# A change to a kernel

A Trainium2 kernel in raw Bass. Each change is traced through the code before it is run; then its result is given, and at the end why.

## The inputs

From the reference program:

~~~python
D_MODEL = 1024
BATCH = 1
SEQ = 1024
DEPTH = 1
CHUNK = 64
Q_BLOCK = 128
ATTN_WIDTH = D_MODEL // 2
POOL_WIDTH = D_MODEL - ATTN_WIDTH
DIFF_HEAD_DIM = 64
N_ATTN_HEADS = ATTN_WIDTH // (2 * DIFF_HEAD_DIM)
POOL_WINDOWS = (2, 4, 8, 16)
N_POOL_GROUPS = len(POOL_WINDOWS)
POOL_GROUP = POOL_WIDTH // N_POOL_GROUPS
IN_COLS = 3 * ATTN_WIDTH + POOL_WIDTH
N_BUCKETS = 32
MAX_DISTANCE = 128
N_EXPERTS = 32
TOP_K = 4
D_FF = D_MODEL
SWIGLU_LIMIT = 7.0
SWIGLU_ALPHA = 1.702
EXPERT_BLOCK = 128
DEEPNORM_ALPHA = (2.0 * DEPTH) ** 0.25
DEEPNORM_BETA = (8.0 * DEPTH) ** -0.25
LN_EPS = 1e-5
kernel_name = "hybrid_diffattn_pool_moe_deepnorm_adaln"
_drawn_inputs = setup_inputs
def setup_inputs(seed: int = 0) -> dict:
    key = jax.random.key(seed)
    ks = jax.random.split(key, 26)
    f32 = jnp.float32
    nrm = lambda k, shape, s: jax.random.normal(k, shape, f32) * s
    D, L, E, H = D_MODEL, DEPTH, N_EXPERTS, N_ATTN_HEADS
    return {
        "x": nrm(ks[0], (BATCH, SEQ, D), 1.0),
        "c": nrm(ks[1], (BATCH, D), 1.0),
        "w_ada": nrm(ks[2], (L, D, 6 * D), 0.5 * D ** -0.5),
        "b_ada": nrm(ks[3], (L, 6 * D), 0.01),
        "w_in": nrm(ks[4], (L, D, IN_COLS), D ** -0.5),
        "lambda_q1": nrm(ks[5], (L, DIFF_HEAD_DIM), 0.1),
        "lambda_k1": nrm(ks[6], (L, DIFF_HEAD_DIM), 0.1),
        "lambda_q2": nrm(ks[7], (L, DIFF_HEAD_DIM), 0.1),
        "lambda_k2": nrm(ks[8], (L, DIFF_HEAD_DIM), 0.1),
        "subln_g": 1.0 + nrm(ks[9], (L, 2 * DIFF_HEAD_DIM), 0.1),
        "rel_bias": nrm(ks[10], (N_BUCKETS, H), 0.5),
        "w_pool": nrm(ks[11], (L, N_POOL_GROUPS, POOL_GROUP, POOL_GROUP), POOL_GROUP ** -0.5),
        "b_pool": nrm(ks[12], (L, N_POOL_GROUPS, POOL_GROUP), 0.01),
        "pool_scale": 1.0 + nrm(ks[13], (L, POOL_WIDTH), 0.1),
        "w_out": nrm(ks[14], (L, D, D), D ** -0.5 * DEEPNORM_BETA),
        "ln1_g": 1.0 + nrm(ks[15], (L, D), 0.1),
        "ln1_b": nrm(ks[16], (L, D), 0.01),
        "w_router": nrm(ks[17], (L, D, E), D ** -0.5),
        "b_router": nrm(ks[18], (L, E), 0.01),
        "w_gate_up": nrm(ks[19], (L, E, D, 2 * D_FF), D ** -0.5),
        "b_gate_up": nrm(ks[20], (L, E, 2 * D_FF), 0.01),
        "w_down": nrm(ks[21], (L, E, D_FF, D), D_FF ** -0.5 * DEEPNORM_BETA),
        "b_down": nrm(ks[22], (L, E, D), 0.01),
        "ln2_g": 1.0 + nrm(ks[23], (L, D), 0.1),
        "ln2_b": nrm(ks[24], (L, D), 0.01),
    }
def setup_inputs(seed=0):
    import zlib
    import numpy as np
    out = dict(_drawn_inputs(seed))
    spreads = {}
    factors = {'b_ada': 6.403,
     'lambda_q1': 200.0,
     'lambda_k1': 8.0,
     'lambda_q2': 8.0,
     'lambda_k2': 8.0,
     'subln_g': 5.283,
     'rel_bias': 4.17,
     'b_pool': 8.0,
     'pool_scale': 5.219,
     'ln1_b': 4.928,
     'b_router': 25.421,
     'b_gate_up': 54.578,
     'b_down': 39.984,
     'ln2_b': 5.711}
    for name, (base, spread) in spreads.items():
        noise = np.random.default_rng([zlib.crc32(name.encode()), seed]).standard_normal(out[name].shape)
        drawn = base * np.exp(spread * noise) if base else spread * noise
        out[name] = __import__('jax').numpy.asarray(drawn.astype(out[name].dtype))
    for name, factor in factors.items():
        out[name] = (out[name] * factor).astype(out[name].dtype)
    return out
~~~

## The kernel

This version passes the check below. Parts that the changes do not touch are left out, as marked.

~~~python
from contextlib import ExitStack
import concourse.bass as bass
from concourse import mybir
ALU = mybir.AluOpType
ACT = mybir.ActivationFunctionType
F32 = mybir.dt.float32
BF16 = mybir.dt.bfloat16
I32 = mybir.dt.int32
U32 = mybir.dt.uint32
AX = mybir.AxisListType.X
P = 128
D = 1024
S = 1024
KT = D // P
TT = S // P
HEADS = 4
HD = 64
WINDOWS = (2, 4, 8, 16)
PAD = max(WINDOWS)
E = 32
TOPK = 4
SLOTS = 1024
GROUP = 384
WIDTHS = tuple(range(P, GROUP + 1, 32))
MAX_GROUPS = 42
X_PER_BANK = {1: 4, 2: 2, 3: 1}
STEPS_HEAD = 56
GT = 48
CHUNK = 8 * 512
ALPHA = 2.0 ** 0.25
EPS = 1e-5
FIN_POOL = (1, 3, 5, 7)
LIMIT = 7.0
SIG = 1.702
LAM_INIT = 0.2
MASKED = -1.0e30
NEAR = 2 * P
REL = 3 * P
def build(nc, x, cols_in, rows_in, lnrows, rel_bias, bucket_hot, w_ada, w_head, w_u, w_pool,
          w_out, w_router, w_gu, w_dn, b_moe, out):
    bias_dram = nc.dram_tensor("bias_dram", [HEADS, REL], F32, kind="Internal").ap()
    h2_dram = nc.dram_tensor("h2_dram", [2 * S, D], F32, kind="Internal").ap()
    acc_dram = nc.dram_tensor("acc_dram", [2 * S, D], F32, kind="Internal").ap()
    slot_dram = nc.dram_tensor("slot_dram", [E * SLOTS + P, 2], I32, kind="Internal").ap()
    with ExitStack() as ctx:
        def sb(name, shape, dt=F32):
            return ctx.enter_context(nc.sbuf_tensor(name, shape, dt))
        def sem(name):
            return ctx.enter_context(nc.semaphore(name))
        ring = sb("ring", [P, 6, CHUNK])
        xarea = sb("xarea", [P, TT * D])
        harea = sb("harea", [P, KT * S])
        rows = sb("rows", [P, 5, D])
# ... lines 54 to 56 left out
        vecs = sb("vecs", [P, E + 4 * HD])
        ident = sb("ident", [P, P])
        tri = sb("tri", [P, P], BF16)
        ones = sb("ones", [P, P], BF16)
# ... lines 61 to 78 left out
        top = sb("top", [P, TT, 8])
        topi = sb("topi", [P, TT, 8], U32)
        topf = sb("topf", [P, TT, TOPK])
        gsum = sb("gsum", [P, 3, TT])
        gate = sb("gate", [P, TT, TOPK])
        iote = sb("iote", [P, 2, E])
        maskb = sb("maskb", [P, TT, E], BF16)
        dest = sb("dest", [P, TT * TOPK])
        desti = sb("desti", [P, TT * TOPK], I32)
        entry = sb("entry", [P, TT, TOPK, 2], I32)
        tokid = sb("tokid", [P, TT], I32)
# ... lines 90 to 95 left out
        ps = ctx.enter_context(nc.psum_tensor("ps", [P, 8, 512], F32))
        def bank(b, n=1):
            return ps[:, b:b + n, :].rearrange("p b n -> p (b n)")
        X = xarea[:].rearrange("p (t d) -> p t d", t=TT)
# ... lines 100 to 115 left out
        silu_wide = ubuf[:].rearrange("p i n -> p (i n)")[:, 0:KT * P].rearrange("p (k m) -> p k m", k=KT)
        silu_early = harea[:, 0:KT * P].rearrange("p (k m) -> p k m", k=KT)
        wout = [ring[:, i, :].rearrange("p (k n) -> p k n", k=KT) for i in range(2)]
        oall = rows[:, 0:4, :].rearrange("p a n -> p (a n)").rearrange("p (q h e) -> p q h e", q=TT, h=HEADS)
        tmp = ring[:, 2:4, :].rearrange("p a n -> p (a n)").rearrange("p (i d) -> p i d", i=8)
        r1, x1, ax, xn, h2 = (tmp[:, i, :] for i in range(5))
        h2T = tmp[:, 5, :].rearrange("p (k s) -> p k s", k=KT)
        hotk = rows[:, 0, :].rearrange("p (j e) -> p j e", e=E)
        logits = rows[:, 2, 0:TT * E].rearrange("p (t e) -> p t e", e=E)
        mask = rows[:, 2, TT * E:2 * TT * E].rearrange("p (t e) -> p t e", e=E)
        hotr = rows[:, 1, :].rearrange("p (j e) -> p j e", e=E)
        slotpat = near[:].rearrange("p h n -> p (h n)").bitcast(I32)
        xg = xarea[:, 0:3 * D].rearrange("p (b d) -> p b d", b=3)
        ysb = xarea[:, 3 * D:6 * D].rearrange("p (b d) -> p b d", b=3)
        xT = harea[:, 0:KT * GROUP].rearrange("p (k n) -> p k n", k=KT)
        actT = harea[:, KT * GROUP:2 * KT * GROUP].rearrange("p (k n) -> p k n", k=KT)
        yT = harea[:, 6144:6144 + 2 * GROUP].rearrange("p (i n) -> p i n", i=2)
        et = xarea[:, 6 * D:6 * D + 4 * GROUP].rearrange("p (i n) -> p i n", i=4)
# ... lines 134 to 149 left out
        consts = sem("consts")
        pool_step = sem("pool_step")
        dve_step = sem("dve_step")
# ... lines 153 to 199 left out
        h2_ready = sem("h2_ready")
        ax_stored = sem("ax_stored")
        h2_stored = sem("h2_stored")
        h2T_psum = sem("h2T_psum")
        h2T_ready = sem("h2T_ready")
        log_psum = sem("log_psum")
        log_ready = sem("log_ready")
        gexp_in = sem("gexp_in")
        gexp_ready = sem("gexp_ready")
        mask_ready = sem("mask_ready")
        rank_psum = sem("rank_psum")
        entry_ready = sem("entry_ready")
        zero_ready = sem("zero_ready")
        pads_stored = sem("pads_stored")
# ... lines 214 to 257 left out
        def _(sp):
# ... lines 259 to 265 left out
            sp.dma_start(hot, bucket_hot).then_inc(small_loaded, 16)
            sp.dma_start(vecs[:], rows_in.partition_broadcast(P)).then_inc(small_loaded, 16)
            sp.dma_start(wpool[:], w_pool).then_inc(small_loaded, 16)
            sp.dma_start(wrout[:], w_router).then_inc(small_loaded, 16)
# ... lines 270 to 287 left out
            def load_ada(i):
                if i >= 2:
                    sp.wait_ge(row_psum, i - 1)
                sp.dma_start(ring[:, 2 + i % 2, :], w_ada[4 + i]).then_inc(ada_loaded[2 + i % 2], 16)
            for i in range(4):
                load_ada(i)
            sp.wait_ge(oT_psum, TT)
            sp.dma_start(rows[:], lnrows[0:5].partition_broadcast(P)).then_inc(rows_loaded, 16)
            for i in range(4, 8):
                load_ada(i)
# ... lines 298 to 310 left out
            with sp.Fori(0, MAX_GROUPS) as g:
                w = sp.value_load(gtab[0:1, bass.ds(g, 1)], min_val=0, max_val=4 * GROUP + 3)
                e = sp.value_load(gtab[0:1, bass.ds(g + 3 * GT, 1)], min_val=0, max_val=E - 1)
                with sp.If(w > 0):
                    for c in range(6):
# ... lines 316 to 322 left out
                        sp.dma_start(ring[:, c, :],
                                     (w_gu[bass.ds(e, 1), c] if c < 4 else w_dn[bass.ds(e, 1), c - 4])
                                     .rearrange("a p n -> (a p) n")).then_inc(w_loaded[c], 16)
            sp.dma_start(rows[:, 3:5, :], lnrows[5:7].partition_broadcast(P)).then_inc(rows_loaded, 16)
            sp.wait_ge(experts_done, 1)
            for i in range(TT // 2):
# ... lines 329 to 336 left out
        def _(pool):
            step = [0]
            def link(ins):
                step[0] += 1
                ins.then_inc(pool_step, 1)
                pool.wait_ge(pool_step, step[0])
            link(pool.memset(ident[:], 0.0))
            pool.affine_select(out=ident[:], in_=ident[:], compare_op=ALU.not_equal, fill=1.0, base=0,
                               pattern=[[-1, P]], channel_multiplier=1).then_inc(consts, 1)
            pool.memset(ones[:], 1.0).then_inc(consts, 1)
            link(pool.memset(code_in[:], 0))
            link(pool.memset(flip, 0.0))
            pool.affine_select(out=flip, in_=flip, compare_op=ALU.not_equal, fill=1.0, base=1 - P,
                               pattern=[[1, P]], channel_multiplier=1).then_inc(consts, 1)
            link(pool.memset(tri[:], 1.0))
            pool.affine_select(out=tri[:], in_=tri[:], compare_op=ALU.is_gt, fill=0.0, base=0,
                               pattern=[[1, P]], channel_multiplier=-1).then_inc(consts, 1)
            pool.iota(iote[:, 0, :], [[1, E]], base=0, channel_multiplier=0, allow_small_or_imprecise_dtypes=True).then_inc(consts, 1)
            pool.iota(iote[:, 1, :], [[SLOTS, E]], base=0, channel_multiplier=0, allow_small_or_imprecise_dtypes=True).then_inc(consts, 1)
            pool.iota(cnt16[:, 0, :], [[1, PAD]], base=1, channel_multiplier=0, allow_small_or_imprecise_dtypes=True).then_inc(consts, 1)
            pool.iota(tokid[:], [[P, TT]], base=0, channel_multiplier=1).then_inc(consts, 1)
            pool.iota(iog[:], [[1, GT]], base=0, channel_multiplier=0, allow_small_or_imprecise_dtypes=True).then_inc(consts, 1)
            pool.wait_ge(on_ready, 1)
            pool.iota(slotpat[:, 512:768], [[1, 256]], base=0, channel_multiplier=256).then_inc(pat_step, 1)
# ... lines 361 to 366 left out
                        pool.wait_ge(row_ready, 6)
                    pool.wait_ge(xn_ready, n + 1)
                    pool.tensor_tensor(xn, xn, gain, ALU.mult).then_inc(xg_ready, 1)
            pool.wait_ge(slots_cleared, 16)
            pool.wait_ge(entry_ready, 1)
            for j in range(TT * TOPK):
                pool.indirect_dma_start(out=slot_dram, out_offset=bass.IndirectOffsetOnAxis(ap=desti[:, j:j + 1], axis=0),
                                        in_=entry[:, j // TOPK, j % TOPK, :], in_offset=None,
                                        bounds_check=E * SLOTS - 1, oob_is_err=True).then_inc(slots_written, 16)
            pool.wait_ge(slots_written, 16 * TT * TOPK)
            pool.wait_ge(pads_stored, 16 * 8)
            pool.wait_ge(ax_stored, 16 * TT)
            pool.wait_ge(h2_stored, 16 * TT)
            pool.wait_ge(groups_ready, 1)
            def absorb():
                pool.sem_inc(pool_waited, 1)
            def gather(n, blocks, row, total):
                pool.dma_start(code_in[:, 0:blocks, :],
                               slot_dram[bass.ds(row, blocks * P), :].rearrange("(b p) c -> p b c", p=P)).then_inc(codes_loaded, 16)
                pool.wait_ge(codes_loaded, 16 * n + 16)
                pool.wait_ge(xt_psum, 8 * n + 8)
                absorb()
                for b in range(blocks):
                    pool.indirect_dma_start(out=xg[:, b, :], out_offset=None, in_=h2_dram,
                                            in_offset=bass.IndirectOffsetOnAxis(ap=code_in[:, b, 0:1], axis=0),
                                            bounds_check=2 * S - 1, oob_is_err=True).then_inc(gathered, 16)
                pool.wait_ge(gathered, 16 * total)
                pool.sem_inc(x_here, 1)
# ... lines 395 to 437 left out
            for t in FIN_POOL:
                pool.wait_ge(fn_ready, t + 1)
                pool.tensor_tensor(fin[:, t, :], fin[:, t, :], rows[:, 3, :], ALU.mult).then_inc(fg_ready, 1)
        @block.tensor
        def _(pe):
            mm = nc.tensor.matmul
            tr = nc.tensor.transpose
            def ada_cols(w, bank0, wide):
                for ct in range(4):
                    for k in range(KT):
                        last = mm(ps[:, bank0, ct * P:(ct + 1) * P], w[:, k, ct * P:(ct + 1) * P], wide[:, k, :],
                                  start=(k == 0), stop=(k == KT - 1))
                return last
# ... lines 451 to 454 left out
            pe.wait_ge(small_loaded, 80)
            mm(ps[0:HEADS, 7, 0:REL], relb[:], hot, start=True, stop=True).then_inc(brow_psum, 1)
            pe.wait_ge(consts, 3)
            for hf in range(2):
                pe.wait_ge(xh_ready, 4 * hf + 4)
# ... lines 460 to 473 left out
            def pool_map(g):
                pe.wait_ge(pooled_ready, g + 1)
                if g:
                    pe.wait_ge(pool_out, g)
                for hf in range(2):
                    last = mm(ps[:, 4 + hf, :], wpool[:, g, :], ubuf[:, 2, PAD + hf * 512:PAD + hf * 512 + 512], start=True, stop=True)
                last.then_inc(pool_psum, 1)
# ... lines 481 to 510 left out
                def scores(q):
                    kend = (q + 1) * P
                    for m in range(2):
                        if q:
                            pe.wait_ge(p_ready, 16 * h + 16 + 2 * (q - 1) + m + 1)
                        for c in range(0, kend, 512):
                            n = min(512, kend - c)
                            last = mm(ps[:, 2 * m + c // 512, 0:n], qT[m * HD:(m + 1) * HD, q * P:(q + 1) * P],
                                      kT[m * HD:(m + 1) * HD, c:c + n], start=True, stop=True)
                        last.then_inc(s_psum, 1)
                def values(q):
                    pe.wait_ge(a_ready, TT * h + q + 1)
                    for c in range(q + 1):
                        last = tr(ps[:, 4 + c // 4, (c % 4) * P:(c % 4 + 1) * P], pr[:, q % 2, 0, c * P:(c + 1) * P], ident[:])
                    last.then_inc(at_psum, 1)
                    pe.wait_ge(at_ready, TT * h + TT + q + 1)
                    pe.wait_ge(o_ready, TT * h + q + 1)
                    for c in range(q + 1):
                        last = mm(ps[:, 6, 0:P], aT[:, c * P:(c + 1) * P], vv[:, c * P:(c + 1) * P], start=(c == 0), stop=(c == q))
                    last.then_inc(o_psum, 1)
# ... lines 531 to 535 left out
            def ada_rows(i):
                pe.wait_ge(ada_loaded[2 + i % 2], 16 * (i // 2 + 2))
                if i >= 4:
                    pe.wait_ge(row_ready, i - 3)
                for k in range(KT):
                    last = mm(ps[:, i % 4, :], silu_wide[:, k, :], adac[2 + i % 2][:, k, :], start=(k == 0), stop=(k == KT - 1))
                last.then_inc(row_psum, 1)
# ... lines 543 to 561 left out
            def router(t):
                pe.wait_ge(h2_ready, t + 1)
                if t:
                    pe.wait_ge(h2T_ready, 2 * t)
                for k in range(KT):
                    last = tr(ps[:, 4 + k // 4, (k % 4) * P:(k % 4 + 1) * P], h2[:, k * P:(k + 1) * P], ident[:])
                    if k % 4 == 3:
                        last.then_inc(h2T_psum, 1)
                pe.wait_ge(h2T_ready, 2 * t + 2)
                for k in range(KT):
                    last = mm(ps[:, 6, t * E:(t + 1) * E], h2T[:, k, :], wrout[:, k, :], start=(k == 0), stop=(k == KT - 1))
                last.then_inc(log_psum, 1)
            for t in range(TT):
                if t >= 2:
                    pe.wait_ge(mix_read, t - 1)
                for hf in range(2):
                    for k in range(KT):
                        last = mm(ps[:, 2 * (t % 2) + hf, :], mixT[:, k, t * P:(t + 1) * P], wout[hf][:, k, :],
                                  start=(k == 0), stop=(k == KT - 1))
                last.then_inc(mix_psum, 1)
                if t:
                    if t == 1:
                        pe.wait_ge(mod_ready, 2)
                    router(t - 1)
            router(TT - 1)
            pe.wait_ge(mask_ready, 1)
            pe.wait_ge(consts, 9)
            for t in range(TT):
                for u in range(t + 1):
                    mm(ps[:, 7, t * E:(t + 1) * E], tri[:] if u == t else ones[:], maskb[:, u, :], start=(u == 0), stop=(u == t))
            for u in range(TT):
                last = mm(ps[:, 7, TT * E:TT * E + E], ones[:], maskb[:, u, :], start=(u == 0), stop=(u == TT - 1))
            last.then_inc(rank_psum, 1)
            def turn_x(n, blocks, w=0):
                pe.wait_ge(x_here, n + 1)
                per = X_PER_BANK[blocks]
# ... lines 598 to 611 left out
            def gate_up(g, w):
                pe.wait_ge(xt_ready, 8 * g + 8)
                for j in range(KT):
                    c, o = j // 2, (j % 2) * P
                    if j % 2 == 0:
                        pe.wait_ge(w_loaded[c], 16 * g + 16)
                    pe.wait_ge(gu_read, 8 * g + j + 1)
                    for half, b in ((0, 0), (256, 1)):
                        for k in range(KT):
                            last = mm(ps[:, 2 * (j % 2) + b, 0:w], wslot[c][:, k, half + o:half + o + P], xT[:, k, 0:w],
                                      start=(k == 0), stop=(k == KT - 1))
                    last.then_inc(gu_psum, 1)
            def down_product(g, w, d):
                if d == 0:
                    pe.wait_ge(act_ready, 8 * g + 16)
                if d % 4 == 0:
                    pe.wait_ge(w_loaded[4 + d // 4], 16 * g + 16)
                pe.wait_ge(yT_ready, 8 * g + 8 + d - 1)
                for k in range(KT):
                    last = mm(ps[:, 4 + d % 2, 0:w], wslot[4 + d // 4][:, k, (d % 4) * P:(d % 4 + 1) * P], actT[:, k, 0:w],
                              start=(k == 0), stop=(k == KT - 1))
                last.then_inc(dn_psum, 1)
            def down(g, w):
                blocks = (w + P - 1) // P
                def turn_y(d):
                    pe.wait_ge(yT_ready, 8 * g + 8 + d + 1)
                    if d < 2:
                        pe.wait_ge(xt_ready, 8 * g + 16)
                    else:
                        pe.wait_ge(y_ready, 8 * g + 16 + d - 1)
                    for b in range(blocks):
                        last = tr(ps[:, 6 + d % 2, b * P:(b + 1) * P], yT[:, d % 2, b * P:(b + 1) * P], ident[:])
                    last.then_inc(yt_psum, 1)
                turn_y(0)
                for d in range(2, KT):
                    down_product(g, w, d)
                    turn_y(d - 1)
                pe.reg_load(key_reg, gtab[0:1, bass.ds(g + 1, 1)])
                turn_y(KT - 1)
            pe.wait_ge(entry_ready, 1)
            pe.sem_inc(gu_psum, 8)
            pe.sem_inc(dn_psum, 8)
            pe.wait_ge(groups_ready, 1)
            nb0 = pe.value_load(gtab[0:1, 5 * GT:5 * GT + 1], min_val=0, max_val=3)
            for blocks in (1, 2, 3):
                with pe.If(nb0 == blocks):
# ... lines 658 to 680 left out
        def _(act):
            A = nc.scalar.activation
            act.wait_ge(cols_loaded, 16)
            A(silu[:, 1, :], cols[:, 0:KT], ACT.Sigmoid).then_inc(sig_ready, 1)
            def root(n):
                act.wait_ge(var_ready, n + 1)
                A(ln[:, 1:2], ln[:, 0:1], ACT.Sqrt).then_inc(root_ready, 1)
# ... lines 688 to 696 left out
            act.wait_ge(lam_prod, 1)
            A(lam[:, 2:4], lam[:, 0:2], ACT.Exp).then_inc(lam_ready, 1)
            act.sem_inc(p_ready, 16)
            act.sem_inc(at_ready, TT)
# ... lines 701 to 706 left out
                def probs(q):
                    kend = (q + 1) * P
                    for m in range(2):
                        act.wait_ge(max_ready, 2 * (TT * h + q) + m + 1)
                        if m == 0:
                            act.wait_ge(at_psum, TT * h + q + 1)
                        A(pr[:, q % 2, m, 0:kend], bank(2 * m, 2)[:, 0:kend], ACT.Exp, bias=sm[:, m, 1:2],
                          accum_out=sm[:, m, 2:3]).then_inc(p_ready, 1)
                def evac(q):
                    act.wait_ge(at_psum, TT * h + q + 1 + 2)
                    A(aT[:, 0:(q + 1) * P], bank(4, 2)[:, 0:(q + 1) * P], ACT.Copy).then_inc(at_ready, 1)
                probs(0)
                for q in range(TT):
                    evac(q)
                    if q + 1 < TT:
                        probs(q + 1)
            act.wait_ge(ss_ready, 1)
            A(ss[:, 1, :], ss[:, 0, :], ACT.Sqrt).then_inc(root_ready, 1)
            for t in range(TT):
                root(TT + 2 * t)
                act.wait_ge(norm_ready, TT + 2 * t + 1)
                if t:
                    act.wait_ge(h2_ready, t)
                A(xn, r1, ACT.Identity, bias=ln[:, 3:4], scale=ln[:, 2:3]).then_inc(xn_ready, 1)
                act.wait_ge(x1_ready, t + 1)
                if t:
# ... lines 733 to 736 left out
                A(xn, x1, ACT.Identity, bias=ln[:, 3:4], scale=ln[:, 2:3]).then_inc(xn_ready, 1)
                for b in range(2):
                    act.wait_ge(h2T_psum, 2 * t + b + 1)
                    if t and b == 0:
                        act.wait_ge(log_psum, t)
                    A(h2T[:, 4 * b:4 * b + 4, :].rearrange("p k s -> p (k s)"), ps[:, 4 + b, :], ACT.Copy).then_inc(h2T_ready, 1)
            act.wait_ge(gexp_in, 1)
            A(topf[:], topf[:], ACT.Exp).then_inc(gexp_ready, 1)
            def sigmoids(g, w):
                for j in range(KT):
                    act.wait_ge(g_ready, 8 * g + j + 1)
                    act.wait_ge(act_ready, 8 * g + 8 + j - 1)
                    A(esig[:, j % 2, 0:w], eg[:, j % 2, 0:w], ACT.Sigmoid, scale=SIG).then_inc(esig_ready, 1)
            def move_down(g, w):
                act.wait_ge(bdg_ready, g + 1)
                for d in range(KT):
                    act.wait_ge(dn_psum, 8 * g + 8 + d + 1)
                    act.wait_ge(yt_psum, 8 * g + 8 + d - 1)
                    A(yT[:, d % 2, 0:w], ps[:, 4 + d % 2, 0:w], ACT.Identity, bias=bdg[:, d:d + 1],
                      scale=mod[:, 16 + d:17 + d]).then_inc(yT_ready, 1)
            def load_biases(e):
                act.dma_start(bex[:], b_moe[bass.ds(e, 1)].rearrange("a p n -> (a p) n")).then_inc(bex_loaded, 16)
# ... lines 759 to 766 left out
                def expert(blocks):
                    sigmoids(g, blocks * P)
                    act.wait_ge(act_ready, 8 * g + 16)
                    en = act.value_load(gtab[0:1, bass.ds(g + 1 + 3 * GT, 1)], min_val=0, max_val=E - 1)
                    load_biases(en)
                    move_down(g, blocks * P)
                    act.wait_ge(bex_loaded, 16 * g + 32)
                    act.sem_inc(act_step, 1)
# ... lines 775 to 791 left out
        def _(dve):
            V = nc.vector
            step = [0]
            def link(ins):
                step[0] += 1
                ins.then_inc(dve_step, 1)
                dve.wait_ge(dve_step, step[0])
            roots = [0]
            def stats(src, n, first_free=None):
                for i in range(2):
# ... lines 802 to 804 left out
                    else:
                        ins.then_inc(dve_step, 1)
                        step[0] += 1
                link(V.bn_aggr(mv[:], st[:, 0:2, :].rearrange("p a b -> p (a b)")))
# ... lines 809 to 818 left out
            link(V.tensor_tensor(silu[:, 0, :], silu[:, 1, :], cols[:, 0:KT], ALU.mult))
            V.tensor_copy(silu_early, silu[:, 0, :].unsqueeze(2).to_broadcast([P, KT, P])).then_inc(silu_ready, 1)
            for t in range(TT):
                if t % 4 == 0:
# ... lines 823 to 829 left out
            link(V.tensor_tensor(lamv[:], lv[:, :, 0, :], lv[:, :, 1, :], ALU.mult))
            V.tensor_reduce(lam[:, 0:2], lamv[:], AX, ALU.add).then_inc(lam_prod, 1)
            dve.wait_ge(brow_psum, 1)
            link(V.tensor_copy(brow, ps[0:HEADS, 7, 0:REL]))
            V.tensor_scalar(brow, brow, brow[:, 0:1], None, ALU.subtract).then_inc(brow_ready, 1)
            dve.wait_ge(flip_psum, 1)
            V.tensor_copy(near[:].rearrange("p h n -> p (h n)"), bank(0, 2)).then_inc(near_ready, 1)
# ... lines 837 to 840 left out
            link(V.tensor_scalar(lam[:, 5:6], lam[:, 4:5], -LAM_INIT, None, ALU.add))
            dve.wait_ge(consts, 9)
            link(V.reciprocal(cnt16[:, 1, :], cnt16[:, 0, :]))
            link(V.memset(ubuf[:, :, 0:PAD], 0.0))
            for g, w in enumerate(WINDOWS):
                dve.wait_ge(u_psum, g + 1)
                ins = V.tensor_copy(ubuf[:, 0, PAD:], bank(2 * (g % 2), 2))
                ins.then_inc(u_ready, 1)
                dve.wait_ge(u_ready, g + 1)
                if g:
# ... lines 851 to 858 left out
                link(V.scalar_tensor_tensor(out=ubuf[:, 2, PAD:], in0=ubuf[:, src, PAD:], scalar=1.0 / w,
                                            in1=ubuf[:, 0, PAD:], op0=ALU.mult, op1=ALU.subtract))
                V.tensor_tensor(ubuf[:, 2, PAD:PAD + w], cedge[:, 0:w], ubuf[:, 0, PAD:PAD + w], ALU.subtract).then_inc(pooled_ready, 1)
                dve.wait_ge(pool_psum, g + 1)
                V.tensor_scalar(mixT[:, 4 + g, :], bank(4, 2), cols[:, 33 + g:34 + g], cols[:, 37 + g:38 + g],
                                ALU.add, ALU.mult).then_inc(pool_out, 1)
            V.tensor_copy(silu_wide, silu[:, 0, :].unsqueeze(2).to_broadcast([P, KT, P])).then_inc(silu_ready, 1)
            dve.sem_inc(o_ready, 1)
            dve.sem_inc(at_psum, 2)
            loop_base = step[0]
            with dve.Fori(0, HEADS) as h:
                inner = [0]
                def hlink(ins):
                    inner[0] += 1
                    ins.then_inc(dve_step, 1)
                    dve.wait_ge(dve_step, loop_base + inner[0] + STEPS_HEAD * h)
                def softmax_max(q):
                    kend = (q + 1) * P
                    nk = min(NEAR, kend)
                    for m in range(2):
                        dve.wait_ge(s_psum, 2 * (TT * h + q) + m + 1)
                        s = bank(2 * m, 2)
                        hlink(V.tensor_tensor(s[:, kend - nk:kend], s[:, kend - nk:kend],
                                              near[:, bass.ds(h, 1), NEAR - nk:].rearrange("p a n -> p (a n)"), ALU.add))
                        hlink(V.tensor_reduce(sm[:, m, 0:1], s[:, 0:kend], AX, ALU.max))
                        V.tensor_scalar(sm[:, m, 1:2], sm[:, m, 0:1], -1.0, None, ALU.mult).then_inc(max_ready, 1)
                def combine(q):
                    kend = (q + 1) * P
                    dve.wait_ge(p_ready, 16 * h + 16 + 2 * q + 2)
                    hlink(V.reciprocal(sm[:, :, 3:4], sm[:, :, 2:3]))
                    hlink(V.tensor_scalar(sm[:, 1, 3:4], sm[:, 1, 3:4], lam[:, 5:6], None, ALU.mult))
                    hlink(V.tensor_scalar(pr[:, q % 2, 0, 0:kend], pr[:, q % 2, 0, 0:kend], sm[:, 0, 3:4], None, ALU.mult))
                    V.scalar_tensor_tensor(out=pr[:, q % 2, 0, 0:kend], in0=pr[:, q % 2, 1, 0:kend], scalar=sm[:, 1, 3:4],
                                           in1=pr[:, q % 2, 0, 0:kend], op0=ALU.mult, op1=ALU.add).then_inc(a_ready, 1)
                def keep(q):
                    dve.wait_ge(o_psum, TT * h + q + 1)
                    V.tensor_scalar(oall[:, q, bass.ds(h, 1), :].rearrange("p a e -> p (a e)"), ps[:, 6, 0:P], 1.0, None,
                                    ALU.mult).then_inc(o_ready, 1)
# ... lines 897 to 912 left out
            link(V.reciprocal(ss[:, 2, :], ss[:, 1, :]))
            V.tensor_tensor(oflat, oflat, ss[:, 2, :].unsqueeze(2).to_broadcast([P, TT * HEADS, P]), ALU.mult).then_inc(on_ready, 1)
            for q in range(TT):
                dve.wait_ge(oT_psum, q + 1)
# ... lines 917 to 925 left out
            dve.wait_ge(row_psum, 8)
            V.tensor_tensor(mod[:, 16:24], bank(4, 2).rearrange("p (n m) -> p n m", m=P)[:, :, 0], cols[:, 24:32], ALU.add).then_inc(mod_ready, 1)
            dve.wait_ge(pat_step, 1)
            link(V.memset(slotpat[:, 0:512], 0))
            V.tensor_scalar(slotpat[:, 0:512].rearrange("p (r c) -> p r c", c=2)[:, :, 0], slotpat[:, 512:768],
                            SLOTS - 1, S, ALU.bitwise_and, ALU.bitwise_or).then_inc(zero_ready, 1)
            for t in range(TT):
                dve.wait_ge(mix_psum, t + 1)
                V.tensor_tensor(r1, bank(2 * (t % 2), 2), rows[:, 0, :], ALU.mult).then_inc(mix_read, 1)
                dve.wait_ge(mix_read, t + 1)
                link(V.scalar_tensor_tensor(out=r1, in0=X[:, t, :], scalar=ALPHA, in1=r1, op0=ALU.mult, op1=ALU.add))
                stats(r1, TT + 2 * t, (xn_ready, 2 * t) if t else None)
                dve.wait_ge(xg_ready, 2 * t + 1)
                V.tensor_tensor(x1, xn, rows[:, 4, :], ALU.add).then_inc(x1_ready, 1)
                dve.wait_ge(x1_ready, t + 1)
                stats(x1, TT + 2 * t + 1, (xn_ready, 2 * t + 1))
                dve.wait_ge(xg_ready, 2 * t + 2)
                if t:
                    dve.wait_ge(h2T_psum, 2 * t)
                    dve.wait_ge(h2_stored, 16 * t)
                V.tensor_tensor(h2, xn, rows[:, 1, :], ALU.add).then_inc(h2_ready, 1)
            V.memset(zeros, 0.0).then_inc(zero_ready, 1)
            dve.wait_ge(log_psum, TT)
            link(V.tensor_tensor(logits, ps[:, 6, 0:TT * E].rearrange("p (t e) -> p t e", e=E),
                                 vecs[:, 0:E].unsqueeze(1).to_broadcast([P, TT, E]), ALU.add))
            for t in range(TT):
                link(V.max(top[:, t, :], logits[:, t, :]))
                link(V.max_index(topi[:, t, :], top[:, t, :], logits[:, t, :]))
            V.tensor_tensor(topf[:], top[:, :, 0:TOPK], top[:, :, 0:1].to_broadcast([P, TT, TOPK]), ALU.subtract).then_inc(gexp_in, 1)
            link(V.tensor_copy(dest[:].rearrange("p (t k) -> p t k", k=TOPK), topi[:, :, 0:TOPK]))
            link(V.tensor_tensor(hotk, iote[:, 0:1, :].to_broadcast([P, TT * TOPK, E]),
                                 dest[:].unsqueeze(2).to_broadcast([P, TT * TOPK, E]), ALU.is_equal))
            link(V.tensor_reduce(mask, hotk.rearrange("p (t k) e -> p t e k", k=TOPK), AX, ALU.add))
            V.tensor_copy(maskb[:], mask).then_inc(mask_ready, 1)
            dve.wait_ge(gexp_ready, 1)
            link(V.tensor_reduce(gsum[:, 0, :], topf[:], AX, ALU.add))
            link(V.reciprocal(gsum[:, 1, :], gsum[:, 0, :]))
            link(V.tensor_tensor(entry[:, :, :, 1].bitcast(F32), topf[:], gsum[:, 1, :].unsqueeze(2).to_broadcast([P, TT, TOPK]), ALU.mult))
            link(V.tensor_copy(entry[:, :, :, 0], tokid[:].unsqueeze(2).to_broadcast([P, TT, TOPK])))
            dve.wait_ge(rank_psum, 1)
            link(V.tensor_tensor(mask, ps[:, 7, 0:TT * E].rearrange("p (t e) -> p t e", e=E),
                                 iote[:, 1:2, :].to_broadcast([P, TT, E]), ALU.add))
            for t in range(TT):
                ins = V.tensor_tensor(hotr[:, t * TOPK:(t + 1) * TOPK, :], hotk[:, t * TOPK:(t + 1) * TOPK, :],
                                      mask[:, t:t + 1, :].to_broadcast([P, TOPK, E]), ALU.mult)
                link(ins)
            link(V.tensor_reduce(dest[:], hotr, AX, ALU.add))
            V.tensor_copy(desti[:], dest[:]).then_inc(entry_ready, 1)
            flat = rows[0:1, 2:5, :].rearrange("p a n -> p (a n)")
            le = flat[:, 0:GT * E].rearrange("p (g e) -> p g e", e=E)
            pd = flat[:, GT * E:2 * GT * E].rearrange("p (g e) -> p g e", e=E)
            small = rows[0:1, 0, :]
            cnt, ng, cum, one = (small[:, i * E:(i + 1) * E] for i in range(4))
            eg_, bef, r, ce, n, wd, nb, act_on = (small[:, 256 + i * GT:256 + (i + 1) * GT] for i in range(8))
# ... lines 980 to 986 left out
            def over_g(v):
                return v.unsqueeze(1).to_broadcast([1, GT, E])
            def over_e(v):
                return v.unsqueeze(2).to_broadcast([1, GT, E])
# ... lines 991 to 1024 left out
            def activate(g, w):
# ... lines 1026 to 1028 left out
                def finish(j):
                    dve.wait_ge(esig_ready, 8 * g + j + 1)
                    V.tensor_tensor(actT[:, j, 0:w], eprod[:, j % 2, 0:w], esig[:, j % 2, 0:w], ALU.mult).then_inc(act_ready, 1)
                for j in range(KT):
# ... lines 1033 to 1037 left out
                    dve.wait_ge(gu_read, 8 * g + 2 + j + 1)
                    V.tensor_scalar(eu[:, j % 2, 0:w], eu[:, j % 2, 0:w], -LIMIT, 1.0, ALU.max, ALU.add).then_inc(eu_step, 1)
                    if j == 0:
                        dve.wait_ge(dn_psum, 8 * g + 8)
# ... lines 1042 to 1047 left out
            def move_x(n, blocks):
                dve.wait_ge(gu_psum, 8 * n + 8)
                per = X_PER_BANK[blocks]
                for r in range(KT // per):
                    dve.wait_ge(xt_psum, 8 * n + 8 + (r + 1) * per)
                    V.tensor_copy(xT[:, r * per:(r + 1) * per, 0:blocks * P],
                                  ps[:, 6 + r % 2, 0:per * blocks * P].rearrange("p (i n) -> p i n", i=per)).then_inc(xt_ready, per)
            def results(g, blocks):
                dve.wait_ge(codes_held, g + 1)
                dve.wait_ge(y_added, g + 1)
                for d in range(KT):
                    dve.wait_ge(yt_psum, 8 * g + 8 + d + 1)
                    V.tensor_tensor(ysb[:, 0:blocks, d * P:(d + 1) * P],
                                    ps[:, 6 + d % 2, 0:blocks * P].rearrange("p (b n) -> p b n", n=P),
                                    code_out[:, 0:blocks, 1:2].bitcast(F32).to_broadcast([P, blocks, P]), ALU.mult).then_inc(y_ready, 1)
            dve.sem_inc(gu_read, 2)
            dve.sem_inc(y_ready, 16)
# ... lines 1065 to 1070 left out
                def expert(blocks):
                    activate(g, blocks * P)
                    with dve.If(key == 4 * blocks + 1):
                        move_x(g + 1, 1)
                    with dve.Else():
                        with dve.If(key == 4 * blocks + 2):
                            move_x(g + 1, 2)
                        with dve.Else():
                            move_x(g + 1, 3)
                        dve.sem_inc(dve_left, 1)
                    results(g, blocks)
# ... lines 1082 to 1092 left out
            for hf in range(2):
                for t in range(4 * hf, 4 * hf + 4):
                    if t % 2 == 0:
                        dve.wait_ge(acc_loaded[t // 2], 16)
                    for i in range(2):
                        ins = V.bn_stats(fst[:, t, i, :], fin[:, t, i * 512:(i + 1) * 512])
                        if t % 4 < 3 or i == 0:
                            step[0] += 1
                            ins.then_inc(dve_step, 1)
                link(ins)
                for t in range(4 * hf, 4 * hf + 4):
                    ins = V.bn_aggr(fmv[:, t, :], fst[:, t, :, :].rearrange("p a b -> p (a b)"))
                    if t % 4 < 3:
                        step[0] += 1
                        ins.then_inc(dve_step, 1)
                link(ins)
                part = slice(4 * hf, 4 * hf + 4)
                V.tensor_scalar(fln[:, 0, part], fmv[:, part, 1], EPS, None, ALU.add).then_inc(fvar_ready, 1)
                dve.wait_ge(froot_ready, hf + 1)
                link(V.reciprocal(fln[:, 2, part], fln[:, 1, part]))
                V.scalar_tensor_tensor(out=fln[:, 3, part], in0=fmv[:, part, 0], scalar=-1.0, in1=fln[:, 2, part],
                                       op0=ALU.mult, op1=ALU.mult).then_inc(fnorm_ready, 1)
            for t in range(TT):
                if t in FIN_POOL:
                    dve.wait_ge(fg_ready, FIN_POOL.index(t) + 1)
                else:
                    dve.wait_ge(fn_ready, t + 1)
                    link(V.tensor_tensor(fin[:, t, :], fin[:, t, :], rows[:, 3, :], ALU.mult))
                V.tensor_tensor(fin[:, t, :], fin[:, t, :], rows[:, 4, :], ALU.add).then_inc(out_ready, 1)
def buckets():
    import math
    import numpy as np
    rel = np.arange(REL) - (NEAR - 1)
    n = np.abs(rel)
    large = 8 + (np.log(np.maximum(n, 1).astype(np.float32) / np.float32(8)) / np.float32(math.log(16.0))
                 * np.float32(8)).astype(np.int32)
    bucket = (rel > 0) * 16 + np.where(n < 8, n, np.minimum(large, 15))
    hot = np.zeros((32, REL), np.float32)
    hot[bucket, np.arange(REL)] = 1.0
    return hot
def kernel(**inputs):
# ... lines 1134 to 1137 left out
    def columns(v):
        return v.reshape(-1, P).T
    def tiles(w, n):
        k, m = w.shape
        return w.reshape(k // P, P, m // n, n).transpose(2, 1, 0, 3).reshape(m // n, P, k // P * n)
# ... lines 1143 to 1169 left out
    args = [nc.dram_tensor(k, v.shape, mybir.dt.from_np(v.dtype), kind="ExternalInput").ap() for k, v in arrays.items()]
    out = nc.dram_tensor("out_0_dram", (1, S, D), F32, kind="ExternalOutput").ap()
# ... lines 1172 to 1175 left out
~~~

## The check

Each version is built for the chip and then run in the instruction-level simulator with its race detector on. The run must end, and the outputs must be finite and agree with the reference within bounds. A version can fail by a data race, a semaphore race, a deadlock, NaN or inf, wrong values, a read of memory that it has not written, or a refusal by the build. The simulator fills memory that was never written with NaN and refuses most reads of bytes that still belong to an earlier tile. The race detector takes semaphore waits and drains, with what follows from them, as order. Queue order serves between TensorE's matmuls and transposes, except in the row-tile case below; on another engine it does not order a compute instruction's write after an earlier compute instruction's read, whatever the distance. It also counts as data races, when nothing orders them, two engines on one PSUM bank and 32-partition quadrant, reads included; two matmuls from different row tiles of one tiling mode into one bank and quadrant; and two Pool instructions in which different Q7 cores both read or both write the same 16 partitions, the cores being counted from each operand's start partition. A wait on an engine's compute instruction covers its earlier compute instructions. Most reads of SBUF or PSUM bytes last written under another tensor's name are refused, padding included.

## Change 1, to the kernel above

~~~diff
--- before.py
+++ after.py
@@ -29,6 +29,7 @@
 CHUNK = 8 * 512
 ALPHA = 2.0 ** 0.25
 EPS = 1e-5
+ROUTED = ((0, 6), (6, 8))
 FIN_POOL = (1, 3, 5, 7)
 LIMIT = 7.0
 SIG = 1.702
@@ -120,10 +121,10 @@
         tmp = ring[:, 2:4, :].rearrange("p a n -> p (a n)").rearrange("p (i d) -> p i d", i=8)
         r1, x1, ax, xn, h2 = (tmp[:, i, :] for i in range(5))
         h2T = tmp[:, 5, :].rearrange("p (k s) -> p k s", k=KT)
-        hotk = rows[:, 0, :].rearrange("p (j e) -> p j e", e=E)
-        logits = rows[:, 2, 0:TT * E].rearrange("p (t e) -> p t e", e=E)
-        mask = rows[:, 2, TT * E:2 * TT * E].rearrange("p (t e) -> p t e", e=E)
-        hotr = rows[:, 1, :].rearrange("p (j e) -> p j e", e=E)
+        hotk = harea[:, 0:D].rearrange("p (j e) -> p j e", e=E)
+        hotr = harea[:, D:2 * D].rearrange("p (j e) -> p j e", e=E)
+        logits = harea[:, 2 * D:2 * D + TT * E].rearrange("p (t e) -> p t e", e=E)
+        mask = harea[:, 2 * D + TT * E:2 * D + 2 * TT * E].rearrange("p (t e) -> p t e", e=E)
         slotpat = near[:].rearrange("p h n -> p (h n)").bitcast(I32)
         xg = xarea[:, 0:3 * D].rearrange("p (b d) -> p b d", b=3)
         ysb = xarea[:, 3 * D:6 * D].rearrange("p (b d) -> p b d", b=3)
@@ -203,7 +204,7 @@
         h2T_psum = sem("h2T_psum")
         h2T_ready = sem("h2T_ready")
         log_psum = sem("log_psum")
-        log_ready = sem("log_ready")
+        logits_read = sem("logits_read")
         gexp_in = sem("gexp_in")
         gexp_ready = sem("gexp_ready")
         mask_ready = sem("mask_ready")
@@ -370,6 +371,8 @@
             pool.wait_ge(slots_cleared, 16)
             pool.wait_ge(entry_ready, 1)
             for j in range(TT * TOPK):
+                if j == ROUTED[1][0] * TOPK:
+                    pool.wait_ge(entry_ready, 2)
                 pool.indirect_dma_start(out=slot_dram, out_offset=bass.IndirectOffsetOnAxis(ap=desti[:, j:j + 1], axis=0),
                                         in_=entry[:, j // TOPK, j % TOPK, :], in_offset=None,
                                         bounds_check=E * SLOTS - 1, oob_is_err=True).then_inc(slots_written, 16)
@@ -568,9 +571,18 @@
                     if k % 4 == 3:
                         last.then_inc(h2T_psum, 1)
                 pe.wait_ge(h2T_ready, 2 * t + 2)
+                if t == ROUTED[0][1]:
+                    pe.wait_ge(logits_read, 1)
                 for k in range(KT):
                     last = mm(ps[:, 6, t * E:(t + 1) * E], h2T[:, k, :], wrout[:, k, :], start=(k == 0), stop=(k == KT - 1))
                 last.then_inc(log_psum, 1)
+            def rank(part):
+                pe.wait_ge(mask_ready, part + 1)
+                pe.wait_ge(consts, 9)
+                for t in range(*ROUTED[part]):
+                    for u in range(t + 1):
+                        last = mm(ps[:, 7, t * E:(t + 1) * E], tri[:] if u == t else ones[:], maskb[:, u, :], start=(u == 0), stop=(u == t))
+                last.then_inc(rank_psum, 1)
             for t in range(TT):
                 if t >= 2:
                     pe.wait_ge(mix_read, t - 1)
@@ -583,12 +595,9 @@
                     if t == 1:
                         pe.wait_ge(mod_ready, 2)
                     router(t - 1)
+            rank(0)
             router(TT - 1)
-            pe.wait_ge(mask_ready, 1)
-            pe.wait_ge(consts, 9)
-            for t in range(TT):
-                for u in range(t + 1):
-                    mm(ps[:, 7, t * E:(t + 1) * E], tri[:] if u == t else ones[:], maskb[:, u, :], start=(u == 0), stop=(u == t))
+            rank(1)
             for u in range(TT):
                 last = mm(ps[:, 7, TT * E:TT * E + E], ones[:], maskb[:, u, :], start=(u == 0), stop=(u == TT - 1))
             last.then_inc(rank_psum, 1)
@@ -648,7 +657,7 @@
                     turn_y(d - 1)
                 pe.reg_load(key_reg, gtab[0:1, bass.ds(g + 1, 1)])
                 turn_y(KT - 1)
-            pe.wait_ge(entry_ready, 1)
+            pe.wait_ge(entry_ready, 2)
             pe.sem_inc(gu_psum, 8)
             pe.sem_inc(dn_psum, 8)
             pe.wait_ge(groups_ready, 1)
@@ -722,7 +731,13 @@
                         probs(q + 1)
             act.wait_ge(ss_ready, 1)
             A(ss[:, 1, :], ss[:, 0, :], ACT.Sqrt).then_inc(root_ready, 1)
+            def gates(part):
+                a, b = ROUTED[part]
+                act.wait_ge(gexp_in, part + 1)
+                A(topf[:, a:b, :], topf[:, a:b, :], ACT.Exp).then_inc(gexp_ready, 1)
             for t in range(TT):
+                if t == TT - 1:
+                    gates(0)
                 root(TT + 2 * t)
                 act.wait_ge(norm_ready, TT + 2 * t + 1)
                 if t:
@@ -740,8 +755,7 @@
                     if t and b == 0:
                         act.wait_ge(log_psum, t)
                     A(h2T[:, 4 * b:4 * b + 4, :].rearrange("p k s -> p (k s)"), ps[:, 4 + b, :], ACT.Copy).then_inc(h2T_ready, 1)
-            act.wait_ge(gexp_in, 1)
-            A(topf[:], topf[:], ACT.Exp).then_inc(gexp_ready, 1)
+            gates(1)
             def sigmoids(g, w):
                 for j in range(KT):
                     act.wait_ge(g_ready, 8 * g + j + 1)
@@ -929,7 +943,46 @@
             link(V.memset(slotpat[:, 0:512], 0))
             V.tensor_scalar(slotpat[:, 0:512].rearrange("p (r c) -> p r c", c=2)[:, :, 0], slotpat[:, 512:768],
                             SLOTS - 1, S, ALU.bitwise_and, ALU.bitwise_or).then_inc(zero_ready, 1)
+            def choose(part):
+                a, b = ROUTED[part]
+                n = b - a
+                dve.wait_ge(log_psum, b)
+                V.tensor_tensor(logits[:, a:b], ps[:, 6, a * E:b * E].rearrange("p (t e) -> p t e", e=E),
+                                vecs[:, 0:E].unsqueeze(1).to_broadcast([P, n, E]), ALU.add).then_inc(logits_read, 1)
+                dve.wait_ge(logits_read, part + 1)
+                for t in range(a, b):
+                    link(V.max(top[:, t, :], logits[:, t, :]))
+                    link(V.max_index(topi[:, t, :], top[:, t, :], logits[:, t, :]))
+                V.tensor_tensor(topf[:, a:b, :], top[:, a:b, 0:TOPK], top[:, a:b, 0:1].to_broadcast([P, n, TOPK]),
+                                ALU.subtract).then_inc(gexp_in, 1)
+                js = slice(a * TOPK, b * TOPK)
+                link(V.tensor_copy(dest[:, js].rearrange("p (t k) -> p t k", k=TOPK), topi[:, a:b, 0:TOPK]))
+                link(V.tensor_tensor(hotk[:, js, :], iote[:, 0:1, :].to_broadcast([P, n * TOPK, E]),
+                                     dest[:, js].unsqueeze(2).to_broadcast([P, n * TOPK, E]), ALU.is_equal))
+                link(V.tensor_reduce(mask[:, a:b], hotk[:, js, :].rearrange("p (t k) e -> p t e k", k=TOPK), AX, ALU.add))
+                V.tensor_copy(maskb[:, a:b, :], mask[:, a:b]).then_inc(mask_ready, 1)
+            def slots(part):
+                a, b = ROUTED[part]
+                n = b - a
+                js = slice(a * TOPK, b * TOPK)
+                dve.wait_ge(gexp_ready, part + 1)
+                link(V.tensor_reduce(gsum[:, 0, a:b], topf[:, a:b, :], AX, ALU.add))
+                link(V.reciprocal(gsum[:, 1, a:b], gsum[:, 0, a:b]))
+                link(V.tensor_tensor(entry[:, a:b, :, 1].bitcast(F32), topf[:, a:b, :],
+                                     gsum[:, 1, a:b].unsqueeze(2).to_broadcast([P, n, TOPK]), ALU.mult))
+                link(V.tensor_copy(entry[:, a:b, :, 0], tokid[:, a:b].unsqueeze(2).to_broadcast([P, n, TOPK])))
+                dve.wait_ge(mask_ready, part + 1)
+                dve.wait_ge(rank_psum, 2 * part + 1)
+                link(V.tensor_tensor(mask[:, a:b], ps[:, 7, a * E:b * E].rearrange("p (t e) -> p t e", e=E),
+                                     iote[:, 1:2, :].to_broadcast([P, n, E]), ALU.add))
+                for t in range(a, b):
+                    link(V.tensor_tensor(hotr[:, t * TOPK:(t + 1) * TOPK, :], hotk[:, t * TOPK:(t + 1) * TOPK, :],
+                                         mask[:, t:t + 1, :].to_broadcast([P, TOPK, E]), ALU.mult))
+                link(V.tensor_reduce(dest[:, js], hotr[:, js, :], AX, ALU.add))
+                V.tensor_copy(desti[:, js], dest[:, js]).then_inc(entry_ready, 1)
             for t in range(TT):
+                if t == TT - 1:
+                    choose(0)
                 dve.wait_ge(mix_psum, t + 1)
                 V.tensor_tensor(r1, bank(2 * (t % 2), 2), rows[:, 0, :], ALU.mult).then_inc(mix_read, 1)
                 dve.wait_ge(mix_read, t + 1)
@@ -945,32 +998,9 @@
                     dve.wait_ge(h2_stored, 16 * t)
                 V.tensor_tensor(h2, xn, rows[:, 1, :], ALU.add).then_inc(h2_ready, 1)
             V.memset(zeros, 0.0).then_inc(zero_ready, 1)
-            dve.wait_ge(log_psum, TT)
-            link(V.tensor_tensor(logits, ps[:, 6, 0:TT * E].rearrange("p (t e) -> p t e", e=E),
-                                 vecs[:, 0:E].unsqueeze(1).to_broadcast([P, TT, E]), ALU.add))
-            for t in range(TT):
-                link(V.max(top[:, t, :], logits[:, t, :]))
-                link(V.max_index(topi[:, t, :], top[:, t, :], logits[:, t, :]))
-            V.tensor_tensor(topf[:], top[:, :, 0:TOPK], top[:, :, 0:1].to_broadcast([P, TT, TOPK]), ALU.subtract).then_inc(gexp_in, 1)
-            link(V.tensor_copy(dest[:].rearrange("p (t k) -> p t k", k=TOPK), topi[:, :, 0:TOPK]))
-            link(V.tensor_tensor(hotk, iote[:, 0:1, :].to_broadcast([P, TT * TOPK, E]),
-                                 dest[:].unsqueeze(2).to_broadcast([P, TT * TOPK, E]), ALU.is_equal))
-            link(V.tensor_reduce(mask, hotk.rearrange("p (t k) e -> p t e k", k=TOPK), AX, ALU.add))
-            V.tensor_copy(maskb[:], mask).then_inc(mask_ready, 1)
-            dve.wait_ge(gexp_ready, 1)
-            link(V.tensor_reduce(gsum[:, 0, :], topf[:], AX, ALU.add))
-            link(V.reciprocal(gsum[:, 1, :], gsum[:, 0, :]))
-            link(V.tensor_tensor(entry[:, :, :, 1].bitcast(F32), topf[:], gsum[:, 1, :].unsqueeze(2).to_broadcast([P, TT, TOPK]), ALU.mult))
-            link(V.tensor_copy(entry[:, :, :, 0], tokid[:].unsqueeze(2).to_broadcast([P, TT, TOPK])))
-            dve.wait_ge(rank_psum, 1)
-            link(V.tensor_tensor(mask, ps[:, 7, 0:TT * E].rearrange("p (t e) -> p t e", e=E),
-                                 iote[:, 1:2, :].to_broadcast([P, TT, E]), ALU.add))
-            for t in range(TT):
-                ins = V.tensor_tensor(hotr[:, t * TOPK:(t + 1) * TOPK, :], hotk[:, t * TOPK:(t + 1) * TOPK, :],
-                                      mask[:, t:t + 1, :].to_broadcast([P, TOPK, E]), ALU.mult)
-                link(ins)
-            link(V.tensor_reduce(dest[:], hotr, AX, ALU.add))
-            V.tensor_copy(desti[:], dest[:]).then_inc(entry_ready, 1)
+            slots(0)
+            choose(1)
+            slots(1)
             flat = rows[0:1, 2:5, :].rearrange("p a n -> p (a n)")
             le = flat[:, 0:GT * E].rearrange("p (g e) -> p g e", e=E)
             pd = flat[:, GT * E:2 * GT * E].rearrange("p (g e) -> p g e", e=E)
~~~

### Trace

1. The hunks, in order.
   - `ROUTED = ((0, 6), (6, 8))` splits the eight token tiles.
   - `hotk`, `hotr`, `logits`, `mask` move from `rows` 0 to 2 into `harea` columns 0:1024, 1024:2048, 2048:2304, 2304:2560.
   - `log_ready` becomes `logits_read`.
   - Pool waits for `entry_ready` 2 at j = 24.
   - PE: `router(6)` waits for `logits_read` 1; `rank(part)` writes bank 7; `rank(0)` precedes `router(7)`; the later `entry_ready` wait becomes 2.
   - ACT: `gates(0)` runs before t = 7 and `gates(1)` after the loop.
   - DVE: `choose(0)` runs before t = 7; `slots(0)`, `choose(1)`, `slots(1)` come after the loop, replacing the single routing block.

2. Does the new order deadlock? At t = 7 DVE enters `choose(0)`, which waits `log_psum` 6, raised by `router(5)`. PE issues `router(5)` in trip t = 6, after mix(6). It needs `h2_ready` 6 (DVE trip 5) and `h2T_ready` 12 (ACT trip 5). None needs DVE trip 7.
   In trip 7 PE runs mix(7), which waits `mix_read` 6 from DVE trip 5, then `router(6)`. Its transposes need `h2_ready` 7, raised in DVE trip 6. Its logits need `logits_read` 1, raised by the first instruction of `choose(0)`.

3. ACT trip 6 copies h2T after `h2T_psum` 13 and `log_psum` 6, both reachable. Trip 7 starts with `gates(0)`, needing `gexp_in` 1 from `choose(0)`, which itself needs nothing from ACT trip 7. Of what DVE trip 7 then needs, `mix_psum` 8, `h2T_psum` 14 and the roots come from PE and ACT work already released.
   PE `rank(0)` needs `mask_ready` 1 from `choose(0)`, and `router(7)` needs `h2_ready` 8 from DVE trip 7. The cycle does not form here.

4. The tail: `slots(0)` waits `gexp_ready` 1, `mask_ready` 1, `rank_psum` 1. `choose(1)` waits `log_psum` 8, from `router(7)`. `rank(1)` waits `mask_ready` 2. `slots(1)` waits `gexp_ready` 2 and `rank_psum` 3. PE increments of `rank_psum` are `rank(0)` = 1, `rank(1)` = 2, counts = 3, so `2 * part + 1` gives 1 and 3. The wait of 3 also covers the count columns 256:288.

5. Bank 6: can `choose(0)` read it during a matmul? `log_psum` 6 says `router(5)` is complete. The next PE work is mix(7) in banks 2 and 3 and transposes in banks 4 and 5. The next write to bank 6 stands behind `pe.wait_ge(logits_read, 1)`. `choose(1)` reads columns 192:256 after `log_psum` 8, when PE turns to bank 7. The `start` of `router(7)` clears bits over the bank, not data (the Trainium skill, PSUM), so tile 6's logits survive.

6. Bank 7: `slots(0)` reads columns 0:192 after `rank_psum` 1. PE's next write there is `rank(1)`, behind `mask_ready` 2, which DVE raises in `choose(1)`, after the linked read of `slots(0)`. `router(7)` in between uses banks 4, 5 and 6. Groups within `rank` run one after another, each finished before the next `start`. During the loop no printed line uses bank 7 otherwise.

7. Arithmetic of ranks: `rank(1)` at t = 6 sums `maskb` u = 0 to 6, `ones` for u < 6 and `tri` for u = 6, as in the removed loop. `maskb[:, 0:6]` comes from `choose(0)`, `maskb[:, 6:8]` from `choose(1)`; the count loop follows both.

8. Hazards inside DVE. The `logits` write is waited through `logits_read` part + 1. `top`, `topi`, `dest`, `hotk` and the `mask` reduction are linked. The `maskb` copy reads `mask`, and `slots` overwrites `mask` only after `dve.wait_ge(mask_ready, part + 1)`. The `topf` subtraction is waited through ACT and `gexp_ready`. The two parts touch disjoint slices of `topf`, `dest`, `mask`, `maskb` and `gsum`. `link` counts on `step[0]`, and the extra links before `stats` are counted in issue order.

9. Pool: j = 0 to 23 reads `desti` and `entry` of tiles 0 to 5 after `entry_ready` 1; j = 24 waits for 2. DVE meanwhile writes tiles 6 and 7 only. `entry` of a part precedes the `desti` increment by links. A wait of 1 on `entry_ready` in an unprinted line would be weaker now; no printed line keeps one besides Pool's first.

10. Shapes: n = 6 gives `hotk[:, 0:24, :]`, regrouped to [P, 6, 32, 4]; n = 2 gives 8 rows. `js` matches `(t k)`. Column ranges total 2560 of 8192. The first 6 and last 2 tiles cover all eight. The operands stay SBUF or one PSUM input on VectorE, fp32 as before, and ACT sees `topf` slices in SBUF.

11. Is `harea` free when `choose(0)` writes it? `silu_early` is long consumed. Printed later users are `xT`, `actT`, `yT`, all after `groups_ready`. `xT` at 0:3072 is written by `move_x` on DVE after the linked reduction of `hotr`. The remaining question is `mixT`, read by mix(7), which is not known complete before `choose(0)`. Its definition is left out. It has KT * S columns, as does `harea`. Its `mixT[:, 4 + g, :]` is written before the head loop, where the normalised input must still be live. Sizes and names suit `harea` for that input and ring slots for `mixT`, but no printed line settles it.

12. `zeros` is likewise defined out of sight, and its memset sits between `choose(0)` and `slots(0)`. If it overlapped 0:2560, `hotk` would be lost. No printed line says so.

13. `rows`: with the block gone from it, is the `flat` section ordered after earlier readers? DVE writes `rows[0:1, ...]` after `rank_psum` 3. Pool's gain reads are covered by `xg_ready` 16, and DVE's own by `h2_ready` through PE. The rows hold `lnrows` values, so those bytes are written.

14. Weighing: every printed semaphore count balances, bank reads are fenced, and slices are disjoint. The riskiest new access is the `harea` write in `choose(0)` before mix(7) is known complete; it rests on `mixT` and `zeros` lying elsewhere, which is likely but unprinted. For bank 6 the closing line is `pe.wait_ge(logits_read, 1)`. The forecast is a pass, with a data race on `harea` as the main alternative.

Verdict before the run: it passes the check (chance of passing: 77 in 100).

### Result

The version passed the check.

## Why change 1 passed

A near version failed with a data race:

~~~text
PsumBankConflict: PSUM bank conflict (core 0): PE WRITE(ps) and the earlier DVE READ(ps) both use PSUM bank 6, partitions 0-31, and nothing orders them: the earlier instruction is DVE instruction #580 and engine PE is only synchronized with DVE instructions through #579.
Prior Instruction I-8150 : DVE TensorTensor wait:S[log_psum]>=6 out=[dt.float32@harea_set+2048:[[8192, 128], [1, 192]]] in=[dt.float32@ps_set+3072:[[4096, 128], [1, 192]], dt.float32@vecs_set:[[288, 128], [0, 6], [1, 32]]] op=AluOpType.add  update:S[dve_step]++1
[cut]
~~~

From that version to this one:

~~~diff
--- before.py
+++ after.py
@@ -205,5 +205,5 @@
         h2T_ready = sem("h2T_ready")
         log_psum = sem("log_psum")
-        log_ready = sem("log_ready")
+        logits_read = sem("logits_read")
         gexp_in = sem("gexp_in")
         gexp_ready = sem("gexp_ready")
@@ -572,4 +572,6 @@
                         last.then_inc(h2T_psum, 1)
                 pe.wait_ge(h2T_ready, 2 * t + 2)
+                if t == ROUTED[0][1]:
+                    pe.wait_ge(logits_read, 1)
                 for k in range(KT):
                     last = mm(ps[:, 6, t * E:(t + 1) * E], h2T[:, k, :], wrout[:, k, :], start=(k == 0), stop=(k == KT - 1))
@@ -656,5 +658,5 @@
                 pe.reg_load(key_reg, gtab[0:1, bass.ds(g + 1, 1)])
                 turn_y(KT - 1)
-            pe.wait_ge(entry_ready, 1)
+            pe.wait_ge(entry_ready, 2)
             pe.sem_inc(gu_psum, 8)
             pe.sem_inc(dn_psum, 8)
@@ -946,6 +948,7 @@
                 n = b - a
                 dve.wait_ge(log_psum, b)
-                link(V.tensor_tensor(logits[:, a:b], ps[:, 6, a * E:b * E].rearrange("p (t e) -> p t e", e=E),
-                                     vecs[:, 0:E].unsqueeze(1).to_broadcast([P, n, E]), ALU.add))
+                V.tensor_tensor(logits[:, a:b], ps[:, 6, a * E:b * E].rearrange("p (t e) -> p t e", e=E),
+                                vecs[:, 0:E].unsqueeze(1).to_broadcast([P, n, E]), ALU.add).then_inc(logits_read, 1)
+                dve.wait_ge(logits_read, part + 1)
                 for t in range(a, b):
                     link(V.max(top[:, t, :], logits[:, t, :]))
@@ -970,5 +973,5 @@
                 link(V.tensor_copy(entry[:, a:b, :, 0], tokid[:, a:b].unsqueeze(2).to_broadcast([P, n, TOPK])))
                 dve.wait_ge(mask_ready, part + 1)
-                dve.wait_ge(rank_psum, part + 1)
+                dve.wait_ge(rank_psum, 2 * part + 1)
                 link(V.tensor_tensor(mask[:, a:b], ps[:, 7, a * E:b * E].rearrange("p (t e) -> p t e", e=E),
                                      iote[:, 1:2, :].to_broadcast([P, n, E]), ALU.add))
@@ -999,5 +1002,4 @@
             choose(1)
             slots(1)
-            dve.wait_ge(rank_psum, 3)
             flat = rows[0:1, 2:5, :].rearrange("p a n -> p (a n)")
             le = flat[:, 0:GT * E].rearrange("p (g e) -> p g e", e=E)
~~~

The place most likely to break is PSUM bank 6. `choose(0)` reads columns 0:192 there while tile 6's logits are still to be written into the same bank and the same 32-partition quadrants by `mm(ps[:, 6, t * E:(t + 1) * E], ...)` in `router(6)`. `log_psum` 6 orders the read after `router(5)`, but says nothing about the next write. The line that does is `pe.wait_ge(logits_read, 1)` under `if t == ROUTED[0][1]`, met by `.then_inc(logits_read, 1)` on the very instruction that reads the bank.

The near version lacked both and had `link(...)` instead, which raises only `dve_step`; PE does not wait for that read. Its message names the pair: the DVE TensorTensor with `wait:S[log_psum]>=6` reading `ps` over `[1, 192]`, and a PE write to bank 6, with PE synchronized only through DVE instruction #579, one short of #580.

The rule, two engines on one bank and quadrant being a conflict, is in the check's text, the message and the Trainium skill's PSUM page, which calls it a hardware error and reports it at disjoint columns too.

In the starting kernel the read stood after `dve.wait_ge(log_psum, TT)`, when no further bank 6 logits matmul of the router remained, so `router` needed no return wait.

The trace in hindsight. The forecast was right. Step 5 decided it: it names bank 6 and quotes the closing wait. Recounted: `rank_psum` 1, 2, 3 against waits 1 and 3; `harea` 1024 + 1024 + 256 + 256 = 2560 of 8192; 24 and 8 routing rows; `h2T_ready` 12 from ACT trip 5 and `h2T_psum` 13 at ACT trip 6. Steps 11 and 12 rest on left-out definitions of `mixT` and `zeros`; the pass settles that no unordered or corrupting overlap with them showed in the simulator. Step 9's doubt about an unprinted `entry_ready` wait also produced no failure.

To carry over. When a read of a PSUM bank is moved ahead of later matmuls into other columns of that bank, check that the writing engine waits for a semaphore raised by that read itself or by a later compute instruction of the reading engine, or is otherwise ordered after the read; disjoint columns do not separate two engines.
